# A change to a kernel

A Trainium2 kernel in Tile. Each change is traced through the code before it is run; then its result is given, and at the end why.

## The inputs

From the reference program:

~~~python
D_MODEL = 1024
BATCH = 1
SEQ = 1024
DEPTH = 1
CHUNK = 64
PLE_DIM = 256
N_MIXERS = 3
LN_EPS = 1e-5
DEEPNORM_ALPHA = (2 * DEPTH) ** 0.25
DEEPNORM_BETA = (8 * DEPTH) ** -0.25
A_HEADS = 4
A_DK = D_MODEL // 8
A_DV = D_MODEL // 4
A_CONV = 4
B_HEADS = 4
B_DK = D_MODEL // 8
B_DV = D_MODEL // 4
B_RANK = 16
B_TAU = 16.0
C_EXPAND = 128
C_HEADS = D_MODEL // C_EXPAND
C_DV = D_MODEL // C_HEADS
N_EXPERTS = 16
N_GROUPS = 4
EXPERTS_PER_GROUP = N_EXPERTS // N_GROUPS
TOP_K = 2
D_EXPERT = D_MODEL // 2
N_A = (DEPTH + N_MIXERS - 1) // N_MIXERS
N_B = (DEPTH + N_MIXERS - 2) // N_MIXERS
N_C = DEPTH // N_MIXERS
A_PROJ = 2 * A_HEADS * A_DK + 2 * A_HEADS * A_DV + 2 * A_HEADS
B_PROJ = 2 * B_HEADS * B_DK + 2 * B_HEADS * B_DV + B_RANK
C_PROJ = 2 * C_HEADS * C_EXPAND + 2 * C_HEADS * C_DV
kernel_name = 'hybrid_mlstm_gla_hgrn2_moe_trunk'
~~~

The reference program's inputs, by name, type and shape:

~~~text
x: float32 [1, 1024, 1024]
p: float32 [1, 1, 1024, 256]
ln1_g: float32 [1, 1024]
ln1_b: float32 [1, 1024]
ln2_g: float32 [1, 1024]
ln2_b: float32 [1, 1024]
mlstm_w_in: float32 [1, 1024, 3080]
mlstm_conv: float32 [1, 4, 1024]
mlstm_gate_b: float32 [1, 8]
mlstm_norm_g: float32 [1, 1024]
mlstm_w_out: float32 [1, 1024, 1024]
gla_w_in: float32 [0, 1024, 3088]
gla_w_a2: float32 [0, 16, 512]
gla_b_a: float32 [0, 512]
gla_norm_g: float32 [0, 1024]
gla_w_out: float32 [0, 1024, 1024]
hgrn_w_in: float32 [0, 1024, 4096]
hgrn_lb: float32 [1, 1024]
hgrn_norm_g: float32 [0, 1024]
hgrn_w_out: float32 [0, 1024, 1024]
router_w: float32 [1024, 16]
router_b: float32 [16]
exp_w_gate: float32 [1, 16, 1024, 512]
exp_w_up: float32 [1, 16, 1024, 512]
exp_w_down: float32 [1, 16, 512, 1024]
ple_w_proj: float32 [1, 256, 1024]
ple_w_gate: float32 [1, 1024, 1024]
~~~

## The kernel

This version passes the check below. Parts that the changes do not touch are left out, as marked.

~~~python
import math
from contextlib import ExitStack
import numpy as np
import concourse.bacc as bacc
import concourse.bass as bass
import concourse.tile as tile
from concourse import mybir
from concourse.bass_utils import run_bass_kernel_spmd
F32 = mybir.dt.float32
F32R = mybir.dt.float32r
BF = mybir.dt.bfloat16
I32 = mybir.dt.int32
AF = mybir.ActivationFunctionType
ALU = mybir.AluOpType
AX = mybir.AxisListType
PSUM = bass.MemoryType.PSUM
DRAM = bass.MemoryType.DRAM
T = 1024
D = 1024
NT = T // 128
ND = D // 128
H = 4
DK = 128
DV = 256
NE = 16
# ... lines 26 to 31 left out
BIG = 1.0e38
NMINI = 9
OVER = 128 * NE + 64 * NMINI
NOVER = 16
ORDER = [r for p in zip(range(NMINI), range(NMINI, NE)) for r in p] + list(range(NE - NMINI, NMINI))
POOL_SHARE = 4
def trunk(ctx, tc, io, out):
    nc = tc.nc
    V, S, G, PE, SP = nc.vector, nc.scalar, nc.gpsimd, nc.tensor, nc.sync
    def pool(name, bufs=1, **kw):
# ... lines 42 to 44 left out
    def split(hi, lo, src, eng=None):
        S.activation(hi, src, AF.Copy)
        (eng or V).tensor_tensor(lo, src, f32(hi), op=ALU.subtract)
    def product(ps, terms, start=True, stop=True):
        n = len(terms)
        for i, (a, b) in enumerate(terms):
            PE.matmul(ps, a, b, start=start and i == 0, stop=stop and i == n - 1)
    const = ctx.enter_context(pool("const"))
    dram = ctx.enter_context(tc.tile_pool(name="dram", bufs=1, space=DRAM))
    num_d = dram.tile([NT, 128, H, DV], F32, name="num_d")
    sig_d = dram.tile([NT, 128, H, DV], F32, name="sig_d")
    row_d = dram.tile([2, H, T], F32, name="row_d")
    x1_d = dram.tile([T, D], F32, name="x1_d")
    y_d = dram.tile([OVER + 128 * NOVER, D], F32, name="y_d")
    cm = const.tile([128, 3, 128], F32, name="cm")
    ident, tri, mpos = cm[:, 0], cm[:, 1], cm[:, 2]
    identr = const.tile([128, 128], F32R, name="identr")
    onec = const.tile([128, 4], F32, name="onec")
    epsc = const.tile([128, 1], F32, name="epsc")
    SPC = const.tile([128, H, NT, 4], F32, name="spc")
    den, ssq, hs, flo = (SPC[:, :, :, i] for i in range(4))
    rt = const
    slot = rt.tile([128, 2, NT], I32, name="slot")
    wtk = rt.tile([128, 2, NT], F32, name="wtk")
    val = rt.tile([128, NE, NT], F32, name="val")
    slf = rt.tile([128, 2, NT], F32, name="slf")
    rid = rt.tile([128, NE], I32, name="rid")
    trips = rt.tile([128, 1], I32, name="trips")
    obase = rt.tile([128, NE], F32, name="obase")
    oend = rt.tile([128, NE], F32, name="oend")
    c16 = rt.tile([128, 2, NE], F32, name="c16")
    io16, io16r = c16[:, 0], c16[:, 1]
    slots1 = rt.tile([128, 192], BF, name="slots1")
    tokid = rt.tile([128, NT, 2], BF, name="tokid")
    pcol = rt.tile([128, 1], F32, name="pcol")
    trb = rt.tile([128, 2, 128], BF, name="trb")
# ... lines 81 to 88 stand in the diff
        S.dma_start(c16, io["c16"].to_broadcast([128, 2, NE]))
        S.dma_start(pcol, io["pcol"])
        S.dma_start(s192, io["s192"].to_broadcast([128, 192]))
        S.dma_start(tk0, io["tokid"])
        S.dma_start(rb, io["rb"].to_broadcast([128, NE]))
# ... lines 94 to 100 stand in the diff
        wpool = pa.enter_context(pool("wA"))
        pmm = pa.enter_context(pool("pmm", bufs=3, space=PSUM))
        pr = ExitStack()
        rp = pr.enter_context(pool("rec", bufs=2, side="right"))
# ... lines 105 to 111 stand in the diff
        XL = [xpool.tile([128, ND, 512], F32R, name=f"xl{i}") for i in range(2)]
        def load_x(half, k2):
            raw = rp.tile([128, T], F32, name="xr", tag="qk", bufs=4)
            SP.dma_start(raw, io["xt"][half, k2])
            for k in (2 * k2, 2 * k2 + 1):
                split(XH[half][:, k], XL[half][:, k], raw[:, 512 * (k % 2):512 * (k % 2) + 512])
        def load_w(src, n):
            raw = wpool.tile([128, 1056], F32, name="wr", tag="wr", bufs=3)[:, :n]
            SP.dma_start(raw, src)
            hi = wpool.tile([128, 1056], F32R, name="wh", tag="wh", bufs=4)[:, :n]
            lo = wpool.tile([128, 1056], F32R, name="wl", tag="wl", bufs=4)[:, :n]
            split(hi, lo, raw)
            return hi, lo
        QK = {}
        def qk_units(*us, first=False):
            w, z = {}, {}
            for u in us:
                w[u] = [p.rearrange("p (k c) -> p k c", k=ND) for p in load_w(io["wqk"][u], ND * 128)]
                z[u] = rp.tile([128, T + 3], F32, name="z")
                G.memset(z[u][:, 0:3], 0.0)
            for half in range(2):
                ps = {u: pmm.tile([128, 512], F32, name="mm") for u in us}
                for k in range(ND):
                    if first and k % 2 == 0:
                        load_x(half, k // 2)
                    for u in us:
                        wh, wl = w[u]
                        product(ps[u], [(wh[:, k], XH[half][:, k]), (wh[:, k], XL[half][:, k]),
                                        (wl[:, k], XH[half][:, k])], k == 0, k == ND - 1)
                for u in us:
                    S.activation(z[u][:, 3 + 512 * half:515 + 512 * half], ps[u], AF.Copy)
            for u in us:
                a = rp.tile([128, T], F32, name="qk", tag="qk", bufs=4)
# ... lines 145 to 153 left out
        def vo_product(ps, w, t):
            half, o = divmod(t, 4)
            for k in range(ND):
                wh, wl = w[k // 4]
                xh = XH[half][:, k, 128 * o:128 * o + 128]
                xl = XL[half][:, k, 128 * o:128 * o + 128]
# ... lines 160 to 162 left out
        zg = rp.tile([128, NT, 2 * H], F32, name="zg", bufs=1)
        def v_unit(h):
            n = 264 if h == 0 else 256
            w = vo_weights(io["wv0"] if h == 0 else io["wv"][h - 1], n)
            for t in range(NT):
                ps = pmm.tile([128, 512], F32, name="mm")
                vo_product(ps[:, :n], w, t)
                vh = rp.tile([128, 258], F32R, name="vh", bufs=9)
                vl = rp.tile([128, 258], F32R, name="vl", bufs=9)
                split(vh[:, :256], vl[:, :256], ps[:, :256])
                G.tensor_copy(vh[:, 256:258], onec[:, 0:2])
                G.tensor_copy(vl[:, 256:258], onec[:, 1:3])
# ... lines 175 to 186 left out
        g4 = lambda name: rp.tile([128, NT, H], F32, name=name, bufs=1)
        li, lf, nlf, acol, bcol, wks = (g4(n) for n in ("li", "lf", "nlf", "acol", "bcol", "wks"))
        bc = rp.tile([128, H, 3, NT], F32, name="bc", bufs=1)
        decay = rp.tile([128, H, NT], F32, name="decay", bufs=1)
        def gates():
            V.tensor_tensor(zg, zg, gbias[:, None, :].to_broadcast([128, NT, 2 * H]), op=ALU.add)
# ... lines 193 to 196 left out
            S.activation(ex, ex, AF.Exp)
            S.activation(ex, ex, AF.Ln, bias=1.0)
            V.tensor_scalar(lf, fg, 0.0, None, op0=ALU.min)
            V.tensor_tensor(lf, lf, ex, op=ALU.subtract)
            V.tensor_scalar(nlf, lf, -1.0, None, op0=ALU.mult)
            M = rp.tile([128, NT, 128], F32, name="M", tag="wt", bufs=2)[:H]
            mm = rp.tile([H, 3, NT], F32, name="mrow", bufs=1)
            mx = rp.tile([H, NT + 1], F32, name="mst", bufs=1)
            V.memset(mx[:, 0:1], 0.0)
            pt = psm.tile([128, 128], F32, name="sm")
            for c in range(NT):
                PE.matmul(pt[:H, c:c + 1], lf[:, c], onec[:, 0:1], start=True, stop=True)
            V.tensor_copy(mm[:, 1], pt[:H, :NT])
            br = [pmm.tile([128, 512], F32, name="mm") for _ in range(2)]
            for c in range(NT):
                o = br[c // 4][:H, 128 * (c % 4):128 * (c % 4) + 128]
                PE.matmul(o, li[:, c], ident, start=True, stop=False)
                PE.matmul(o, nlf[:, c], tri, start=False, stop=True)
            for c in range(NT):
                brow = rp.tile([H, 128], F32, name="brow")
                V.tensor_copy(brow, br[c // 4][:H, 128 * (c % 4):128 * (c % 4) + 128])
                V.tensor_tensor_scan(M[:, c], brow, brow, mx[:, c:c + 1], op0=ALU.max, op1=ALU.max)
                V.tensor_tensor(mx[:, c + 1:c + 2], M[:, c, 127:128], mm[:, 1, c:c + 1], op=ALU.add)
            V.tensor_copy(mm[:, 0], mx[:, :NT])
            V.tensor_copy(mm[:, 2], M[:, :, 127])
            SP.dma_start(row_d[0], M.rearrange("h c j -> h (c j)"))
            wi = rp.tile([128, NT, 128], F32, name="wi", tag="wt", bufs=2)[:H]
            V.tensor_tensor(wi, mm[:, 0, :, None].to_broadcast([H, NT, 128]), M, op=ALU.subtract)
            S.activation(wi, wi, AF.Exp)
            SP.dma_start(row_d[1], wi.rearrange("h c j -> h (c j)"))
            pb = psm.tile([128, 128], F32, name="sm")
            for h in range(H):
                PE.matmul(pb[:, 24 * h:24 * h + 24], sel[:, h], mm.rearrange("h a c -> h (a c)"),
                          start=True, stop=True)
            V.tensor_copy(bc.rearrange("p h a c -> p (h a c)"), pb[:, :24 * H])
            pa_ = psm.tile([128, 128], F32, name="sm")
            PE.matmul(pa_[:, :NT * H], tri, lf.rearrange("p c h -> p (c h)"), start=True, stop=True)
            V.tensor_copy(acol.rearrange("p c h -> p (c h)"), pa_[:, :NT * H])
            V.tensor_tensor(bcol, li, acol, op=ALU.subtract)
            pm = psm.tile([128, 128], F32, name="sm")
            for c in range(NT):
                PE.transpose(pm[:, H * c:H * c + H], M[:, c], ident[:H, :H])
            V.tensor_tensor(flo.rearrange("p h c -> p c h"), acol,
                            pm[:, :NT * H].rearrange("p (c h) -> p c h", c=NT), op=ALU.add)
            S.activation(flo, flo, AF.Exp, scale=-1.0)
            V.tensor_tensor(wks, bcol, bc[:, :, 2].rearrange("p h c -> p c h"), op=ALU.subtract)
            S.activation(wks, wks, AF.Exp)
            V.tensor_scalar(wks, wks, KSCALE, None, op0=ALU.mult)
            V.tensor_tensor(decay, bc[:, :, 0], bc[:, :, 2], op=ALU.subtract)
            S.activation(decay, decay, AF.Exp)
# ... lines 247 to 253 stand in the diff
                V.scalar_tensor_tensor(wt[:, c], mb[:, c], bcol[:, c, h:h + 1], mpos,
                                       op0=ALU.subtract, op1=ALU.max)
            S.activation(wt, wt, AF.Exp, scale=-1.0)
            q, kk = QK[2 * h], QK[2 * h + 1]
            C = CH = CL = None
            small = lambda name: rp.tile([128, 128], F32R, name=name)
            for c in range(NT):
                cs = slice(128 * c, 128 * c + 128)
                qh, ql, kh, kl = small("qh"), small("ql"), small("kh"), small("kl")
                split(qh, ql, q[:, cs])
                split(kh, kl, kk[:, cs], G)
                st = psm.tile([128, 128], F32, name="sm")
                product(st, [(kh, qh), (kh, ql), (kl, qh)])
                P = rp.tile([128, 128], F32, name="P")
                V.scalar_tensor_tensor(P, st, KSCALE, wt[:, c], op0=ALU.mult, op1=ALU.mult)
                ph, pl = small("ph"), small("pl")
                split(ph, pl, P)
                vh, vl = VH[h, c], VL[h, c]
                nu = pnu.tile([128, 258], F32, name="nu")
                if c:
                    qs = rp.tile([128, 128], F32, name="qs")
                    G.tensor_tensor(qs, q[:, cs], wb[:, c], op=ALU.mult)
                    sh, sl = small("sh"), small("sl")
                    split(sh, sl, qs, G)
                    product(nu, [(sh, CH), (sh, CL), (sl, CH)], True, False)
                product(nu, [(ph, vh), (ph, vl), (pl, vh)], c == 0, True)
                nb = rp.tile([128, 256], F32, name="nb", bufs=3)
                S.activation(nb, nu[:, :256], AF.Copy)
                SP.dma_start(num_d[c, :, h], nb)
                sq = rp.tile([128, 256], F32, name="sq", bufs=1)
# ... lines 284 to 287 left out
                kn = psm.tile([128, 128], F32, name="sm")
                PE.transpose(kn, kk[:, cs], ident)
                uh, ul = small("uh"), small("ul")
                sc = wks[:, c, h:h + 1]
                S.activation(uh, kn, AF.Copy, scale=sc)
                V.scalar_tensor_tensor(ul, kn, sc, f32(uh), op0=ALU.mult, op1=ALU.subtract)
                U = puu.tile([128, 258], F32, name="U")
                product(U, [(uh, vh), (uh, vl), (ul, vh)])
                Cn = rp.tile([128, 258], F32, name="C")
# ... lines 297 to 301 left out
                CH = rp.tile([128, 258], F32R, name="CH")
                CL = rp.tile([128, 258], F32R, name="CL")
# ... lines 304 to 306 left out
        S.dma_start(gbias, io["gbias"].to_broadcast([128, 2 * H]))
        S.dma_start(sel, io["sel"])
# ... lines 309 to 317 left out
        for h in range(H):
            rec(h)
            if h == 1:
                zt = rp.tile([128, T], F32, name="zt", tag="mb", bufs=1)
                G.memset(zt, 0.0)
# ... lines 323 to 343 left out
        V.tensor_tensor(rd, rd, flo, op=ALU.max)
        V.reciprocal(rd, rd)
        V.tensor_tensor(tmp, rd, rd, op=ALU.mult)
        V.tensor_tensor(tmp, tmp, ssq, op=ALU.mult)
        S.activation(tmp, tmp, AF.Sqrt, bias=epsc, scale=1.0 / DV)
        V.reciprocal(tmp, tmp)
        V.tensor_tensor(hs, rd, tmp, op=ALU.mult)
        WH, WL = [], []
        def load_wout(k):
            raw = wpool.tile([128, 1056], F32, name="wr", tag="wr", bufs=3)[:, :D]
            SP.dma_start(raw, io["wout"][:, k])
            wh = wo.tile([128, D], F32R, name=f"woh{k}")
            wl = wo.tile([128, D], F32R, name=f"wol{k}")
            S.activation(wh, raw, AF.Copy, scale=ng[:, k:k + 1])
            V.scalar_tensor_tensor(wl, raw, ng[:, k:k + 1], f32(wh), op0=ALU.mult, op1=ALU.subtract)
            WH.append(wh)
            WL.append(wl)
# ... lines 361 to 365 left out
        def transposed(p, hi, lo, tagbase):
            res = []
            for i, src in enumerate((hi, lo)):
                dst = p.tile([128, ND, 128], F32R, name=f"{tagbase}{i}")
                for half in range(2):
                    pt = ptr.tile([128, 4, 128], F32R, name="tr")
                    for k in range(4):
                        kk = 4 * half + k
                        PE.transpose(pt[:, k], src[:, 128 * kk:128 * kk + 128], identr)
                    if i == 0:
                        S.activation(dst[:, 4 * half:4 * half + 4], f32(pt), AF.Copy)
                    else:
                        V.tensor_copy(dst[:, 4 * half:4 * half + 4], f32(pt))
                res.append(dst)
            return res
        def mixed(t):
# ... lines 382 to 390 left out
            split(yh, yl, nm.rearrange("p h e -> p (h e)"), G)
# ... lines 392 to 394 left out
    with ExitStack() as pb_:
# ... lines 396 to 403 left out
        S.dma_start(g1, io["ln1_g"].to_broadcast([128, D]))
        S.dma_start(b1, io["ln1_b"].to_broadcast([128, D]))
# ... lines 406 to 416 left out
        def norm1(t, z):
            xr = op.tile([128, D], F32, name="xres")
            SP.dma_start(xr, io["x"][128 * t:128 * t + 128])
            bs = op.tile([128, 2, 6], F32, name="bs")
            for n in range(2):
                ns = slice(512 * n, 512 * n + 512)
                V.scalar_tensor_tensor(z[:, ns], xr[:, ns], ALPHA, PSZ[t, n], op0=ALU.mult, op1=ALU.add)
                V.bn_stats(bs[:, n], z[:, ns])
            mv = op.tile([128, 4], F32, name="mv")
            V.bn_aggr(mv[:, 0:2], bs)
            S.activation(mv[:, 2:3], mv[:, 1:2], AF.Sqrt, bias=epsc)
            V.reciprocal(mv[:, 2:3], mv[:, 2:3])
            V.scalar_tensor_tensor(mv[:, 3:4], mv[:, 0:1], -1.0, mv[:, 2:3], op0=ALU.mult, op1=ALU.mult)
            S.activation(z, z, AF.Identity, bias=mv[:, 3:4], scale=mv[:, 2:3])
            V.tensor_tensor(z, z, g1, op=ALU.mult)
            V.tensor_tensor(z, z, b1, op=ALU.add)
            SP.dma_start(x1_d[128 * t:128 * t + 128], z)
            xh = op.tile([128, D], F32R, name="xh2")
            xl = op.tile([128, D], F32R, name="xl2")
            split(xh, xl, z, G)
            return xh, xl
        def logits(t, x):
            xth, xtl = transposed(op, *x, "xt")
            pl = prt.tile([128, 512], F32, name="pl")
            for k in range(ND):
                product(pl[:32, :128], [(RW[:, k].rearrange("p a e -> p (a e)"), xth[:, k]),
                                        (RZ[:, k].rearrange("p a e -> p (a e)"), xtl[:, k])],
                        k == 0, k == ND - 1)
            lt = op.tile([32, 128], F32, name="lt")
# ... lines 446 to 451 stand in the diff
            for n in range(2):
                ps = pmm.tile([128, 512], F32, name="mm")
                PSZ[t, n] = ps
                project(t, yt, ps, n)
                if n == 0 and t + 1 < NT:
                    ytn = mixed(t + 1)
            yt = ytn
            z = op.tile([128, D], F32, name="zres")
# ... lines 460 to 467 stand in the diff
        pm_ = ExitStack()
        mp = pm_.enter_context(pool("moe", bufs=2, side="right", reuse_waits="tile"))
        pmm = pe_.enter_context(pool("pmm3", bufs=4, space=PSUM, reuse_waits="tile"))
        ptr = pe_.enter_context(pool("ptr3", bufs=3, space=PSUM, reuse_waits="tile"))
        pix = pe_.enter_context(pool("pix3", bufs=1, space=PSUM, reuse_waits="tile"))
        pieces = [0]
        def new_piece():
            return (wp.tile([128, 2048], F32R, name="whi"), wp.tile([128, 2048], F32R, name="wlo"))
        def split_piece(raw, shape, into=None, eng=None):
            hi, lo = into or new_piece()
            pieces[0] += 1
            split(hi, lo, raw, eng or (G if pieces[0] % POOL_SHARE == 0 else V))
            a, b = shape
            return (hi.rearrange("p (a b) -> p a b", a=a), lo.rearrange("p (a b) -> p a b", a=a))
        def load_part(fetch, m, into=(None, None), eng=None):
            res = []
# ... lines 484 to 490 stand in the diff
            for c in range(NT):
                PE.matmul(pi[:width, :2], e[:, c], tokid[:, c], start=c == 0, stop=c == NT - 1)
            idx = mp.tile([128, 1], I32, name="idx", bufs=4)
            idf = mp.tile([128, 2], F32, name="idf", bufs=4)
            V.tensor_copy(idf[:width], pi[:width, :2])
            V.tensor_tensor(idx[:width], idf[:width, 0:1], idf[:width, 1:2], op=ALU.add)
            return idx
        def gather_x(idx, n):
            xg = mp.tile([128, D], F32, name="xg", tag="xg")
            G.indirect_dma_start(out=xg[:n], out_offset=None, in_=x1_d,
                                 in_offset=bass.IndirectOffsetOnAxis(ap=idx[:n, :1], axis=0))
            xh = mp.tile([128, D], F32R, name="xh", bufs=1)
            xl = mp.tile([128, D], F32R, name="xl", bufs=1)
            split(xh[:n], xl[:n], xg[:n])
            return xh, xl
        def tr_full(hi, lo, nk, name):
            res = []
            for i, src in enumerate((hi, lo)):
                dst = mp.tile([128, nk, 128], F32R, name=f"{name}{i}")
                for q in range(nk // 4):
                    pt = ptr.tile([128, 4, 128], F32R, name="tr")
                    for k in range(4):
                        kk = 4 * q + k
                        PE.transpose(pt[:, k], src[:, 128 * kk:128 * kk + 128], identr)
                    if i == 0:
                        S.activation(dst[:, 4 * q:4 * q + 4], f32(pt), AF.Copy)
                    else:
                        V.tensor_copy(dst[:, 4 * q:4 * q + 4], f32(pt))
                res.append(dst)
            return res
        def tr_mini(hi, lo, nk, name):
            dst = mp.tile([128, nk, 128], F32R, name=name, bufs=1)
            for q in range(nk // 4):
                pt = ptr.tile([128, 4, 128], F32R, name="tr")
                for k in range(4):
                    kk = 4 * q + k
                    for i, src in enumerate((hi, lo)):
                        PE.transpose(pt[:, k, 64 * i:64 * i + 64], src[:64, 128 * kk:128 * kk + 128],
# ... lines 529 to 532 left out
        def first_full(x, w):
            ps = pmm.tile([128, 512], F32, name="mm")
            xh, xl = x
            for k in range(ND):
                wh, wl = w[k // 4]
                product(ps, [(xh[:, k], wh[:, k % 4]), (xh[:, k], wl[:, k % 4]),
                             (xl[:, k], wh[:, k % 4])], k == 0, k == ND - 1)
            return ps
# ... lines 541 to 546 left out
        def fold(ps, dst):
            t = mp.tile([64, 512], F32, name="fold", bufs=1)
            S.activation(t, ps[64:], AF.Copy)
            V.tensor_tensor(dst, ps[:64], t, op=ALU.add)
        def hidden(g, u, n):
            sg = mp.tile([128, DE], F32, name="sg", bufs=1)
            S.activation(sg[:n], g[:n], AF.Silu)
            V.tensor_tensor(sg[:n], sg[:n], u[:n], op=ALU.mult)
            hh = mp.tile([128, DE], F32R, name="hh", bufs=1)
            hl = mp.tile([128, DE], F32R, name="hl", bufs=1)
            split(hh[:n], hl[:n], sg[:n])
            return hh, hl
        def full_out(h, w, dst):
            hh, hl = h
            yo = mp.tile([128, D], F32, name="yo")
# ... lines 562 to 570 left out
        def mini_out(h, w, dst):
            yo = mp.tile([128, D], F32, name="yo")
            for n in range(2):
                ps = pmm.tile([128, 512], F32, name="mm")
                ns = slice(512 * n, 512 * n + 512)
                for k in range(NF):
                    wh, wl = w[k // 2]
                    product(ps, [(h[:, k], wh[:, k % 2, ns]), (h[:, k], wl[:, k % 2, ns])],
                            k == 0, k == NF - 1)
                fold(ps, yo[:64, ns])
            dst(yo)
        W3 = (io["eg"], io["eu"], io["ed"])
        FETCH, IDX, X, XM, WG, WU, WD, EM = ({} for _ in range(8))
        mini = lambda i: ORDER[i] < NMINI
        def fetcher(r):
            ev = SP.value_load(rid[0:1, ORDER[r]:ORDER[r] + 1], min_val=0, max_val=NE - 1)
            def fetch(raw, m, half):
                SP.dma_start(raw, W3[m][bass.ds(ev, 1), half].rearrange("o p f -> (o p) f"))
            FETCH[r] = fetch
        def mark(r):
            width = 192 if mini(r) else 128
            e = mp.tile([128, NT, 192], BF, name="e")
            for c in range(NT):
                V.tensor_scalar(e[:, c, :width], slots1[:, :width], val[:, ORDER[r], c:c + 1], None, op0=ALU.is_equal)
            EM[r] = e
        def locate(r):
            e = EM[r]
            i0 = find_tokens(e[:, :, :128], 128)
            X[r] = gather_x(i0, 128)
            if mini(r):
                IDX[r] = find_tokens(e[:, :, 128:192], 64)
        def turn(r):
            X[r] = tr_full(*X[r], ND, "xt")
            if mini(r):
                XM[r] = gather_x(IDX[r], 64)
        def turn_mini(r):
            if mini(r):
                XM[r] = tr_mini(*XM[r], ND, "xm")
        def ffirst(r, m, w):
            return first_full(X[r], w)
        def mfirst(r, m, w, name):
            if not mini(r):
                return None
            s_ = mp.tile([64, DE], F32, name=name, bufs=1)
            fold(first_mini(XM[r], w), s_)
            return s_
        def extra_piece(src, shape):
            raw = wp.tile([128, 2048], F32, name="wraw", bufs=4)
            SP.dma_start(raw, src)
            return split_piece(raw, shape)
        def embed_part(i):
            return [extra_piece(io["pgw"][2 * i + j], (2, D)) for j in range(2)]
        last = NE - 1
        first_slot = lambda i: 128 * ORDER[i] + 64 * min(ORDER[i], NMINI)
        space = [mp.tile([128, D], F32, name="yo") for _ in range(2)]
        used = [0, 0]
        def carve(*shape):
            n = math.prod(shape)
            j = 0 if used[0] + n <= D else 1
# ... lines 630 to 774 stand in the diff
            V.tensor_tensor(ohb[:, 0], ohb[:, 0], io16, op=ALU.mult)
            ef = mp.tile([128, 4], F32, name="ef", bufs=1)
            V.tensor_reduce(ef[:, 0:1], ohb[:, 0], axis=AX.X, op=ALU.add)
            wi = mp.tile([128, 4], I32, name="wi", bufs=1)
            for j in range(2):
# ... lines 780 to 786 stand in the diff
            V.tensor_copy(svb, sv)
            e2 = mp.tile([128, 2, NT, 128], BF, name="e2", tag="xg")
            for k in range(2):
                V.tensor_tensor(e2[:, k], slots1[:, None, :128].to_broadcast([128, NT, 128]),
                                svb[:, k, :, None].to_broadcast([128, NT, 128]), op=ALU.is_equal)
            V.tensor_tensor(e2[:, 0], e2[:, 0], e2[:, 1], op=ALU.add)
            idx = find_tokens(e2[:, 0], 128)
            x = tr_full(*gather_x(idx, 128), ND, "xt")
            def fetch(raw, m, half):
                src = W3[m].rearrange("e i p f -> (e i p) f")
                G.indirect_dma_start(out=raw, out_offset=None, in_=src,
                                     in_offset=bass.IndirectOffsetOnAxis(ap=wi[:, half:half + 1], axis=0))
            own = [new_piece() for _ in range(2)]
            g = first_full(x, load_part(fetch, 0, own))
            u = first_full(x, load_part(fetch, 1, own))
            h = tr_full(*hidden(g, u, 128), NF, "ht")
            full_out(h, load_part(fetch, 2, own), lambda yo: G.indirect_dma_start(
                out=y_d, out_offset=bass.IndirectOffsetOnAxis(ap=wi[:, 2:3], axis=0),
# ... lines 805 to 812 stand in the diff
                fetcher(r + 1)
                turn(r + 1)
            u = first_full(X[r], WU[r])
            hf = hidden(g, u, 128)
            um = mfirst(r, 1, WU[r], "us")
            if r < last:
                WG[r + 1] = load_part(FETCH[r + 1], 0)
            else:
                pwt = extra_piece(io["ppw"], (2, D))
                pxt = extra_piece(io["pt"], (2, D))
            WD[r] = load_part(FETCH[r], 2)
            WU[r + 1] = load_part(FETCH[r + 1], 1) if r < last else embed_part(0)
            if r + 2 < NE:
                mark(r + 2)
            if r < last:
                g = first_full(X[r + 1], WG[r + 1])
            hf = tr_full(*hf, NF, "ht")
            if mini(r):
                hm = tr_mini(*hidden(gm, um, 64), NF, "hm")
            if r < last:
                turn_mini(r + 1)
            if r + 2 < NE:
                locate(r + 2)
            b0 = first_slot(r)
            full_out(hf, WD[r], lambda yo: SP.dma_start(y_d[b0:b0 + 128], yo))
            if r < last:
                gm = mfirst(r + 1, 0, WG[r + 1], "gs")
            if mini(r):
                mini_out(hm, WD[r], lambda yo: SP.dma_start(y_d[b0 + 128:b0 + 192], yo[:64]))
        pm_.close()
        op = pe_.enter_context(pool("fin", bufs=2, side="right", reuse_waits="tile"))
        WE = WU[NE] + embed_part(1)
        PP = []
        for t in range(NT):
            if t % 2 == 0:
                pbuf = wp.tile([128, 2, D], F32, name="pbuf", tag="wraw", bufs=4)
            PP.append(pbuf[:, t % 2])
# ... lines 850 to 859 left out
        S.dma_start(g2, io["ln2_g"].to_broadcast([128, D]))
        S.dma_start(b2, io["ln2_b"].to_broadcast([128, D]))
        def norm2(t):
            ts = slice(128 * t, 128 * t + 128)
            y = [op.tile([128, D], F32, name=f"y{k}") for k in range(2)]
            for k in range(2):
                G.indirect_dma_start(out=y[k], out_offset=None, in_=y_d,
                                     in_offset=bass.IndirectOffsetOnAxis(ap=slot[:, k, t:t + 1], axis=0))
# ... lines 868 to 870 left out
            for k in range(2):
                V.scalar_tensor_tensor(z, y[k], wtk[:, k, t:t + 1], z, op0=ALU.mult, op1=ALU.add)
# ... lines 873 to 878 left out
            V.reciprocal(mv[:, 2:3], mv[:, 2:3])
# ... lines 880 to 883 left out
            xh = op.tile([128, D], F32R, name="xh", bufs=1)
            xl = op.tile([128, D], F32R, name="xl", bufs=1)
            split(xh, xl, z, G)
            return z, xh, xl
        def turn2(xh, xl):
            res = []
            for i, src in enumerate((xh, xl)):
                dst = op.tile([128, ND, 128], F32R, name=f"x2t{i}")
                for q in range(2):
                    pt = ptr.tile([128, 4, 128], F32R, name="tr")
                    for k in range(4):
                        kk = 4 * q + k
                        PE.transpose(pt[:, k], src[:, 128 * kk:128 * kk + 128], identr)
# ... lines 897 to 900 left out
                res.append(dst)
            return res
# ... lines 903 to 923 left out
def _layout(x, p, ln1_g, ln1_b, ln2_g, ln2_b, mlstm_w_in, mlstm_conv, mlstm_gate_b, mlstm_norm_g,
# ... lines 925 to 929 left out
    kp = lambda a: a.reshape(ND, 128, a.shape[1]).transpose(1, 0, 2)
# ... lines 931 to 939 left out
    d["wv0"] = kp(np.concatenate([w[:, v0:v0 + DV], w[:, g0:]], axis=1))
# ... lines 941 to 951 left out
    d["cm"] = np.stack([np.eye(128), low, np.where(low, 0.0, 1.0e5)], axis=1)
    d["sel"] = np.eye(H)[:, :, None] * np.ones(128)
# ... lines 954 to 957 left out
    d["tokid"] = np.stack([np.ones((128, 1)) * 128 * np.arange(NT), i[:, None] * np.ones(NT)], axis=2)
    d["rb"] = c(router_b)[None]
# ... lines 960 to 972 left out
def kernel(**inputs):
    arrays = _layout(**inputs)
    nc = bacc.Bacc("TRN2", target_bir_lowering=False, num_devices=1)
    _build(nc, {n: a.shape for n, a in arrays.items()})
    r = run_bass_kernel_spmd(nc, [arrays], core_ids=[0])
    return r.results[0]["out"].reshape(1, T, D)
~~~

## The check

Each version is built for the chip and then run in the instruction-level simulator with its race detector on. The run must end, and the outputs must be finite and agree with the reference within bounds. A version can fail by a data race, a semaphore race, a deadlock, NaN or inf, wrong values, a read of memory that it has not written, or a refusal by the build. The simulator fills memory that was never written with NaN and refuses most reads of bytes that still belong to an earlier tile. Tile gives a tile its slot at its first write; tiles of one tag take their slots in the order in which the code first writes them, while other ready work may be reordered; a deadlock over slots is found when the kernel is built.

## Change 1, to the kernel above

~~~diff
--- before.py
+++ after.py
@@ -81,8 +81,11 @@
     rb = rt.tile([128, NE], F32, name="rb")
     LG = rt.tile([128, NT, NE], F32, name="LG")
     cur = rt.tile([128, 2], F32, name="cur")
-    AB = rt.tile([128, NT, NE], BF, name="AB")
-    ACC = rt.tile([128, NT + 1, NE], BF, name="ACC")
+    SC = rt.tile([128, NT, NE], F32, name="SC")
+    OH = rt.tile([128, 2, NT, NE], F32, name="OH")
+    AB = rt.tile([128, NE, NT], BF, name="AB")
+    AI = rt.tile([128, NE, NT], BF, name="AI")
+    RS = rt.tile([128, NE, NT], BF, name="RS")
     def routing_constants(p):
         s192 = p.tile([128, 1056], F32, name="s192", tag="wr", bufs=3)[:, :192]
         tk0 = p.tile([128, 1056], F32, name="tk0", tag="wr", bufs=3)[:, :2 * NT].rearrange("p (c i) -> p c i", c=NT)
@@ -94,7 +97,10 @@
         V.tensor_copy(slots1, s192)
         V.tensor_copy(tokid, tk0)
         V.tensor_tensor(trb[:, 0], tri, ident, op=ALU.subtract)
+        V.tensor_scalar(trb[:, 0], trb[:, 0], 1.0, None, op0=ALU.subtract)
         V.memset(trb[:, 1], 1.0)
+        V.memset(RS, 1.0)
+        V.memset(RS[:, :, 0:1], 0.0)
     pw = ExitStack()
     with ExitStack() as pa:
         xpool = pa.enter_context(pool("xT"))
@@ -105,7 +111,7 @@
         psm = pr.enter_context(pool("psm", bufs=2, space=PSUM, side="right"))
         pnu = pr.enter_context(pool("pnu", bufs=2, space=PSUM, side="right"))
         puu = pr.enter_context(pool("puu", bufs=1, space=PSUM, side="right"))
-        sel = rp.tile([H, H, 128], F32, name="sel", bufs=1)
+        sel = rp.tile([128, NT, 128], F32, name="sel", tag="wb", bufs=2)[:H, :H]
         taps = rp.tile([128, 2 * H, 4], F32, name="taps", bufs=1)
         gbias = rp.tile([128, 2 * H], F32, name="gbias", bufs=1)
         XH = [xpool.tile([128, ND, 512], F32R, name=f"xh{i}") for i in range(2)]
@@ -247,7 +253,7 @@
         def rec(h):
             mb = rp.tile([128, NT, 128], F32, name="mb", bufs=1)
             SP.dma_start(mb.rearrange("p c j -> p (c j)"), row_d[0, h][None, :].to_broadcast([128, T]))
-            wb = rp.tile([128, NT, 128], F32, name="wb", bufs=2)
+            wb = rp.tile([128, NT, 128], F32, name="wb", tag="wb", bufs=2)
             SP.dma_start(wb.rearrange("p c j -> p (c j)"), row_d[1, h][None, :].to_broadcast([128, T]))
             wt = rp.tile([128, NT, 128], F32, name="wt", tag="wt", bufs=2)
             for c in range(NT):
@@ -446,6 +452,49 @@
             V.tensor_copy(lt, pl[:32, :128])
             PE.matmul(pl[:, 256:256 + NE], lt, st2, start=True, stop=True)
             V.tensor_copy(LG[:, t], pl[:, 256:256 + NE])
+        def select(c0, c1):
+            n = c1 - c0
+            tt = V.tensor_tensor
+            tmp_ = lambda *sh: op.tile([128, *sh], F32, name=f"sel{len(tmps)}_{n}", bufs=1)
+            tmps = []
+            def new(*sh):
+                t = tmp_(*sh)
+                tmps.append(t)
+                return t
+            over = lambda a, k: a[:, :, None].to_broadcast([128, n, k])
+            flat = lambda a: a.rearrange("p c g -> p (c g)")
+            lg, sc = LG[:, c0:c1], SC[:, c0:c1]
+            bm, sm, sl = new(n), new(n), new(n, NE)
+            V.tensor_reduce(bm, lg, axis=AX.X, op=ALU.max)
+            tt(sc, lg, over(bm, NE), op=ALU.subtract)
+            S.activation(sc, sc, AF.Exp)
+            V.tensor_reduce(sm, sc, axis=AX.X, op=ALU.add)
+            V.reciprocal(sm, sm)
+            tt(sc, sc, over(sm, NE), op=ALU.mult)
+            tt(sl, sc, rb[:, None, :].to_broadcast([128, n, NE]), op=ALU.add)
+            s4 = sl.rearrange("p c (g i) -> p (c g) i", i=4)
+            gmx, gmn = new(n * 4, 2), new(n * 4, 2)
+            tt(gmx, s4[:, :, 0:4:2], s4[:, :, 1:4:2], op=ALU.max)
+            tt(gmn, s4[:, :, 0:4:2], s4[:, :, 1:4:2], op=ALU.min)
+            t1, t2, t3 = new(n, 4), new(n, 4), new(n, 4)
+            tt(flat(t1), gmx[:, :, 0], gmx[:, :, 1], op=ALU.min)
+            tt(flat(t2), gmn[:, :, 0], gmn[:, :, 1], op=ALU.max)
+            tt(flat(t3), gmx[:, :, 0], gmx[:, :, 1], op=ALU.max)
+            tt(t1, t1, t2, op=ALU.max)
+            tt(t1, t3, t1, op=ALU.add)
+            def first_max(o, a, k):
+                V.tensor_reduce(bm, a, axis=AX.X, op=ALU.max)
+                tt(o, a, over(bm, k), op=ALU.is_equal)
+                tt(o, o, io16r[:, None, :k].to_broadcast([128, n, k]), op=ALU.mult)
+                V.tensor_reduce(bm, o, axis=AX.X, op=ALU.max)
+                tt(o, o, over(bm, k), op=ALU.is_equal)
+            first_max(t2, t1, 4)
+            V.tensor_scalar(t2, t2, 1.0, BIG, op0=ALU.subtract, op1=ALU.mult)
+            tt(s4, s4, flat(t2)[:, :, None].to_broadcast([128, n * 4, 4]), op=ALU.add)
+            first_max(OH[:, 0, c0:c1], sl, NE)
+            V.scalar_tensor_tensor(sl, OH[:, 0, c0:c1], -3.0 * BIG, sl, op0=ALU.mult, op1=ALU.add)
+            first_max(OH[:, 1, c0:c1], sl, NE)
+            tt(AB[:, :, c0:c1].rearrange("p e c -> p c e"), OH[:, 0, c0:c1], OH[:, 1, c0:c1], op=ALU.add)
         PSZ = {}
         x1s = None
         for t in range(NT):
@@ -460,8 +509,11 @@
             x1n = norm1(t, z)
             if x1s is not None:
                 logits(t - 1, x1s)
+            if t == NT - 1:
+                select(0, NT - 2)
             x1s = x1n
         logits(NT - 1, x1s)
+        select(NT - 2, NT)
     pw.close()
     with ExitStack() as pe_:
         wp = pe_.enter_context(pool("moew", bufs=6, reuse_waits="tile"))
@@ -484,7 +536,7 @@
             for half in range(2):
                 raw = wp.tile([128, 2048], F32, name="wraw", bufs=4)
                 fetch(raw, m, half)
-                res.append(split_piece(raw, (4, 512) if m < 2 else (2, D), into[half], eng))
+                res.append(split_piece(raw, (4, 512) if m < 2 else (2, D), into[half], eng and eng[half]))
             return res
         def find_tokens(e, width):
             pi = pix.tile([128, 512], F32, name="pi")
@@ -630,145 +682,98 @@
             v = space[j][:, used[j]:used[j] + n]
             used[j] += n
             assert used[j] <= D
-            if len(shape) == 2:
-                v = v.rearrange("p (a b) -> p a b", a=shape[0])
+            if len(shape) > 1:
+                names = "abc"[:len(shape)]
+                v = v.rearrange(f"p ({' '.join(names)}) -> p {' '.join(names)}", **dict(zip(names, shape)))
             return v
-        r3 = lambda: carve(NT, NE)
-        r2 = lambda w=NT: carve(w)
-        def over(a, k=NE):
-            return a[:, :, None].to_broadcast([128, NT, k])
-        def per_e(a):
-            return a[:, None, :].to_broadcast([128, NT, NE])
+        r1 = lambda: carve(NE)
         tt = V.tensor_tensor
-        mx, sm = r2(), r2()
-        sc, sel_ = r3(), r3()
-        V.tensor_reduce(mx, LG, axis=AX.X, op=ALU.max)
-        tt(sc, LG, over(mx), op=ALU.subtract)
-        S.activation(sc, sc, AF.Exp)
-        V.tensor_reduce(sm, sc, axis=AX.X, op=ALU.add)
-        V.reciprocal(sm, sm)
-        tt(sc, sc, over(sm), op=ALU.mult)
-        tt(sel_, sc, per_e(rb), op=ALU.add)
-        s4 = sel_.rearrange("p c (g i) -> p (c g) i", i=4)
-        gmx, gmn = carve(NT * 4, 2), carve(NT * 4, 2)
-        tt(gmx, s4[:, :, 0:4:2], s4[:, :, 1:4:2], op=ALU.max)
-        tt(gmn, s4[:, :, 0:4:2], s4[:, :, 1:4:2], op=ALU.min)
-        t1, t2 = carve(NT, 4), carve(NT, 4)
-        flat = lambda a: a.rearrange("p c g -> p (c g)")
-        tt(flat(t1), gmx[:, :, 0], gmx[:, :, 1], op=ALU.min)
-        tt(flat(t2), gmn[:, :, 0], gmn[:, :, 1], op=ALU.max)
-        tt(t1, t1, t2, op=ALU.max)
-        tt(flat(t2), gmx[:, :, 0], gmx[:, :, 1], op=ALU.max)
-        tt(t1, t2, t1, op=ALU.add)
-        bm = r2()
-        def first_max(a, k):
-            o = carve(NT, k)
-            V.tensor_reduce(bm, a, axis=AX.X, op=ALU.max)
-            tt(o, a, over(bm, k), op=ALU.is_equal)
-            tt(o, o, io16r[:, None, :k].to_broadcast([128, NT, k]), op=ALU.mult)
-            V.tensor_reduce(bm, o, axis=AX.X, op=ALU.max)
-            tt(o, o, over(bm, k), op=ALU.is_equal)
-            return o
-        og = first_max(t1, 4)
-        og16 = og[:, :, :, None].to_broadcast([128, NT, 4, 4])
-        four = lambda a: a.rearrange("p c (g i) -> p c g i", i=4)
-        msk = r3()
-        V.tensor_copy(four(msk), og16)
-        tt(sel_, sel_, msk, op=ALU.mult)
-        V.tensor_scalar(msk, msk, 1.0, BIG, op0=ALU.subtract, op1=ALU.mult)
-        tt(sel_, sel_, msk, op=ALU.add)
-        oh1 = first_max(sel_, NE)
-        V.scalar_tensor_tensor(flat(sel_), flat(oh1), -3.0 * BIG, flat(sel_), op0=ALU.mult, op1=ALU.add)
-        oh2 = first_max(sel_, NE)
-        ab = AB
-        tt(ab, oh1, oh2, op=ALU.add)
-        pref = pix.tile([128, 512], F32, name="pi")[:, :NT * NE].rearrange("p (c e) -> p c e", c=NT)
+        flat = lambda a: a.rearrange("p a b -> p (a b)")
+        over_e = lambda a: a[:, None, :].to_broadcast([128, NT, NE])
+        rows = lambda a: a[:, :, None].to_broadcast([128, NE, NE])
+        cols = lambda a: a[:, None, :].to_broadcast([128, NE, NE])
+        incl = AI
+        V.tensor_tensor_scan(flat(incl), flat(RS), flat(AB), 0.0, op0=ALU.mult, op1=ALU.add)
         cntp = pmm.tile([128, 512], F32, name="mm")[:, :NE]
-        acc = ACC
-        V.memset(acc[:, 0], 0.0)
-        for c in range(NT):
-            tt(acc[:, c + 1], acc[:, c], ab[:, c], op=ALU.add)
-        PE.matmul(flat(pref), trb[:, 0], flat(ab), start=True, stop=False)
-        PE.matmul(flat(pref), trb[:, 1], flat(acc[:, :NT]), start=False, stop=True)
-        PE.matmul(cntp, trb[:, 1], acc[:, NT], start=True, stop=True)
-        scr = r3()
-        for k, oh in enumerate((oh1, oh2)):
-            tt(scr, sc, oh, op=ALU.mult)
-            V.tensor_reduce(wtk[:, k], scr, axis=AX.X, op=ALU.add)
-        den_ = r2()
-        tt(den_, wtk[:, 0], wtk[:, 1], op=ALU.add)
-        V.reciprocal(den_, den_)
-        tt(wtk, wtk, den_[:, None, :].to_broadcast([128, 2, NT]), op=ALU.mult)
-        cnt, key, rank, cap, base, ob = (r2(NE) for _ in range(6))
+        prefp = pix.tile([128, 512], F32, name="pi")[:, :NT * NE]
+        PE.matmul(cntp, trb[:, 1], incl[:, :, NT - 1], start=True, stop=True)
+        PE.matmul(prefp, trb[:, 0], flat(AB), start=True, stop=False)
+        PE.matmul(prefp, trb[:, 1], flat(incl), start=False, stop=True)
+        pref = prefp.rearrange("p (e c) -> p c e", c=NT)
+        cnt, key, rank, cap, base, ob, idr, exc, osl, dlt, zero16 = (r1() for _ in range(11))
+        big = carve(NE, NE)
+        big2 = carve(NE, NE)
         V.tensor_copy(cnt, cntp)
         V.scalar_tensor_tensor(key, cnt, 16.0, io16r, op0=ALU.mult, op1=ALU.add)
-        big = carve(NE, NE)
-        rows = lambda a: a[:, :, None].to_broadcast([128, NE, NE])
-        cols = lambda a: a[:, None, :].to_broadcast([128, NE, NE])
         tt(big, cols(key), rows(key), op=ALU.is_gt)
         V.tensor_reduce(rank, big, axis=AX.X, op=ALU.add)
-        tt(big, cols(rank), rows(io16), op=ALU.is_equal)
-        tt(big, big, cols(io16), op=ALU.mult)
-        idr = r2(NE)
-        V.tensor_reduce(idr, big, axis=AX.X, op=ALU.add)
+        V.tensor_scalar(cap, rank, float(NMINI), 64.0, op0=ALU.is_lt, op1=ALU.mult)
+        tt(big2, cols(rank), rows(io16), op=ALU.is_equal)
+        V.tensor_scalar(cap, cap, 128.0, None, op0=ALU.add)
+        tt(big2, big2, cols(io16), op=ALU.mult)
+        fit, v1 = carve(NT, NE), carve(NT, NE)
+        tt(fit, pref, over_e(cap), op=ALU.is_lt)
+        V.tensor_reduce(idr, big2, axis=AX.X, op=ALU.add)
+        V.scalar_tensor_tensor(v1, pref, 1.0, fit, op0=ALU.add, op1=ALU.mult)
         V.tensor_copy(rid, idr)
+        pk, qk = carve(2, NT, NE), carve(2, NT, NE)
+        va, rk = carve(2, NT), carve(2, NT)
+        both = lambda a: a[:, None].to_broadcast([128, 2, NT, NE])
+        for k in range(2):
+            tt(qk[:, k], OH[:, k], over_e(rank), op=ALU.mult)
+            tt(pk[:, k], OH[:, k], v1, op=ALU.mult)
+        V.tensor_reduce(rk, qk, axis=AX.X, op=ALU.add)
+        V.tensor_reduce(va, pk, axis=AX.X, op=ALU.add)
+        vk = pk.rearrange("p k c e -> p k (c e)").rearrange("p k (e c) -> p k e c", c=NT)
+        for k in range(2):
+            tt(vk[:, k], rk[:, k, None, :].to_broadcast([128, NE, NT]),
+               io16[:, :, None].to_broadcast([128, NE, NT]), op=ALU.is_equal)
+        for k in range(2):
+            tt(vk[:, k], vk[:, k], va[:, k, None, :].to_broadcast([128, NE, NT]), op=ALU.mult)
+        tt(val, vk[:, 0], vk[:, 1], op=ALU.add)
         fetcher(0)
-        WG[0] = load_part(FETCH[0], 0, eng=G)
-        V.tensor_scalar(cap, rank, float(NMINI), 64.0, op0=ALU.is_lt, op1=ALU.mult)
-        V.tensor_scalar(cap, cap, 128.0, None, op0=ALU.add)
+        mark(0)
+        locate(0)
+        WG[0] = load_part(FETCH[0], 0, eng=(G, V))
         V.tensor_scalar(base, rank, float(NMINI), 64.0, op0=ALU.min, op1=ALU.mult)
         V.scalar_tensor_tensor(base, rank, 128.0, base, op0=ALU.mult, op1=ALU.add)
-        exc = r2(NE)
         tt(exc, cnt, cap, op=ALU.subtract)
-        ob8 = carve(NE, 8)
+        ob8 = big[:, :, :8]
         thr = carve(8)
         V.tensor_scalar(thr, io16[:, :8], 128.0, None, op0=ALU.mult)
         tt(ob8, exc[:, :, None].to_broadcast([128, NE, 8]), thr[:, None, :].to_broadcast([128, NE, 8]),
            op=ALU.is_gt)
         V.tensor_reduce(ob, ob8, axis=AX.X, op=ALU.add)
-        zero16 = r2(NE)
         V.memset(zero16, 0.0)
         V.tensor_tensor_scan(oend, ob, zero16, 0.0, op0=ALU.add, op1=ALU.add)
         tt(obase, oend, ob, op=ALU.subtract)
         V.tensor_copy(trips, oend[:, NE - 1:NE])
-        osl, dlt = r2(NE), r2(NE)
         V.scalar_tensor_tensor(osl, obase, 128.0, cap, op0=ALU.mult, op1=ALU.subtract)
         V.tensor_scalar(osl, osl, float(OVER), None, op0=ALU.add)
         tt(dlt, base, osl, op=ALU.subtract)
-        fit, smat = r3(), sel_
-        tt(fit, pref, per_e(cap), op=ALU.is_lt)
-        tt(smat, pref, per_e(osl), op=ALU.add)
-        tt(scr, fit, per_e(dlt), op=ALU.mult)
-        tt(smat, smat, scr, op=ALU.add)
-        v1 = msk
-        V.scalar_tensor_tensor(flat(v1), flat(pref), 1.0, flat(fit), op0=ALU.add, op1=ALU.mult)
-        vk = carve(NE, NT)
-        va = carve(2, NT)
-        rk = r2()
-        for k, oh in enumerate((oh1, oh2)):
-            tt(scr, smat, oh, op=ALU.mult)
-            V.tensor_reduce(slf[:, k], scr, axis=AX.X, op=ALU.add)
-            tt(scr, v1, oh, op=ALU.mult)
-            V.tensor_reduce(va[:, k], scr, axis=AX.X, op=ALU.add)
-            tt(scr, oh, per_e(rank), op=ALU.mult)
-            V.tensor_reduce(rk, scr, axis=AX.X, op=ALU.add)
-            o = vk if k == 0 else big[:, :, :NT]
-            tt(o, rk[:, None, :].to_broadcast([128, NE, NT]), io16[:, :, None].to_broadcast([128, NE, NT]),
-               op=ALU.is_equal)
-            tt(o, o, va[:, k, None, :].to_broadcast([128, NE, NT]), op=ALU.mult)
-        tt(val, vk, big[:, :, :NT], op=ALU.add)
+        smat = v1
+        tt(smat, pref, over_e(osl), op=ALU.add)
+        tt(fit, fit, over_e(dlt), op=ALU.mult)
+        tt(smat, smat, fit, op=ALU.add)
+        for k in range(2):
+            tt(qk[:, k], OH[:, k], smat, op=ALU.mult)
+        V.tensor_reduce(slf, qk, axis=AX.X, op=ALU.add)
         V.tensor_copy(slot, slf)
+        for k in range(2):
+            tt(qk[:, k], OH[:, k], SC, op=ALU.mult)
+        V.tensor_reduce(wtk, qk, axis=AX.X, op=ALU.add)
+        wsum = carve(NT)
+        tt(wsum, wtk[:, 0], wtk[:, 1], op=ALU.add)
+        V.reciprocal(wsum, wsum)
+        tt(wtk, wtk, wsum[:, None, :].to_broadcast([128, 2, NT]), op=ALU.mult)
         V.memset(cur, 0.0)
         V.memset(cur[:, 0:1], float(OVER - 1))
-        mark(0)
-        locate(0)
         turn(0)
-        WU[0] = load_part(FETCH[0], 1, eng=G)
+        WU[0] = load_part(FETCH[0], 1, eng=(V, G))
         mark(1)
-        turn_mini(0)
         n_over = nc.values_load(trips[0:1, 0:1], min_val=0, max_val=NOVER)
         with tc.If(n_over > 0), tc.For_i(0, n_over):
-            ohb = mp.tile([128, 2, NE], F32, name="ohb", bufs=1)
+            ohb = mp.tile([128, 2, NE], F32, name="ohb", tag="ohb", bufs=1)
             V.tensor_scalar(ohb[:, 0], obase, cur[:, 1:2], None, op0=ALU.is_le)
             V.tensor_scalar(ohb[:, 1], oend, cur[:, 1:2], None, op0=ALU.is_gt)
             V.tensor_tensor(ohb[:, 0], ohb[:, 0], ohb[:, 1], op=ALU.mult)
@@ -780,7 +785,7 @@
                 V.tensor_scalar(ef[:, 1:2], ef[:, 0:1], 2.0, float(j), op0=ALU.mult, op1=ALU.add)
                 V.scalar_tensor_tensor(wi[:, j:j + 1], ef[:, 1:2], 128.0, pcol, op0=ALU.mult, op1=ALU.add)
             V.scalar_tensor_tensor(wi[:, 2:3], cur[:, 0:1], 1.0, pcol, op0=ALU.add, op1=ALU.add)
-            sv = mp.tile([128, 2, NT], F32, name="sv", bufs=1)
+            sv = mp.tile([128, 2, NE], F32, name="sv", tag="ohb", bufs=1)[:, :, :NT]
             V.tensor_scalar(sv, slf, cur[:, 0:1], None, op0=ALU.subtract)
             V.tensor_scalar(sv, sv, 0.0, 129.0, op0=ALU.max, op1=ALU.min)
             svb = mp.tile([128, 2, NT], BF, name="svb", bufs=1)
@@ -805,8 +810,9 @@
                 in_=yo, in_offset=None))
             V.tensor_scalar(cur[:, 0:1], cur[:, 0:1], 128.0, None, op0=ALU.add)
             V.tensor_scalar(cur[:, 1:2], cur[:, 1:2], 1.0, None, op0=ALU.add)
+        g = first_full(X[0], WG[0])
+        turn_mini(0)
         locate(1)
-        g = first_full(X[0], WG[0])
         gm = mfirst(0, 0, WG[0], "gs")
         for r in range(NE):
             if r < last:
~~~

### Trace

1. The diff, hunk by hunk.
 - Constants: SC, OH, AI and RS are new; AB becomes [128, NE, NT]; ACC goes.
 - `routing_constants`: `trb[:, 0]` gets a further minus 1; RS is 1.0, with 0.0 at c = 0.
 - `sel` moves to tag "wb", bufs=2, shared with `wb` in `rec`.
 - `select(c0, c1)` is added in the router phase, called for (0, 6) and (6, 8).
 - `load_part` takes a pair of engines.
 - The routing arithmetic is rewritten: `carve` over two "yo" tiles, prefix in "pi" (PSUM, bufs=1), `mark(0)` and `locate(0)` earlier.
 - `turn_mini(0)` moves from before the overflow loop to after it; `g = first_full(X[0], WG[0])` moves ahead of `locate(1)`.
 - `sv` shares tag "ohb" with `ohb`.

2. Prefix algebra. `tri` serves as `PE.matmul(pa_[:, :NT * H], tri, ...)` for an inclusive sum, so tri[k, p] = 1 for k <= p. `trb[:, 0]` becomes 0 for k < p and -1 otherwise. The scan gives incl[e, c] = RS*state + AB, reset at c = 0. The ones matmul over `incl` gives all tokens of chunks 0..c; the `trb[:, 0]` matmul removes those of chunk c with k >= p. At c = 0, p = 0 the result is 0; at c = 7 it is chunks 0..6 plus the earlier rows. All BF values are integers of magnitude at most 8, so exact. The count is `incl[:, :, NT - 1]` summed. The arithmetic holds.

3. Is anything read in `select` before it is written? At t = 7, `logits(6, ...)` has been traced, so LG holds chunks 0..6 and select(0, 6) reads 0..5. After the loop `logits(7)` precedes select(6, 8). `sc` is SC's own slice, and OH and AB slices cover 0..5 and then 6..7. `rb` and `io16r` are filled in `routing_constants`, whose call is not printed. `tmp_` reads `tmps` only when called, after it is bound. The mask (t2 - 1)*BIG leaves -1e38 on losing groups, and -3e38 remains finite.

4. `sel` in tag "wb": it is filled by `S.dma_start(sel, io["sel"])` and read in `gates`. wb for h = 0 takes the other slot; wb for h = 1 waits for `sel`'s last matmul, which belongs to `gates` and needs no `rec` result. No cycle.

5. Carve offsets, in elements. Eleven r1 make 176; big and big2 bring 688; fit and v1 bring 944. pk (256) would pass 1024, so pk and qk take 0..512 of the second tile. va 960, rk 976, thr 984, wsum 992. Both asserts hold. `vk` overwrites pk after `va` has been reduced; `ob8` overwrites big after `rank`; `smat` overwrites v1 after pk. Each is a tracked V access.

6. Operands: `fit`, `v1` and `smat` each take a single PSUM input (`pref`), within the limit of one that the Trainium skill gives for VectorE. GpSimd's halves of the WG[0] and WU[0] splits read SBUF raw tiles only. The matmul outputs are 128 and 16 fp32 columns, inside a bank.

7. "pi" has bufs=1, and `locate(0)` now comes before `tt(smat, pref, over_e(osl), op=ALU.add)`, the last reader of `prefp`. Does `find_tokens` block its own release? Its matmul waits for `smat`. `smat` needs osl, obase, cap and v1, all made from cnt and rank on V; none of them reads idx, xg or e. Other ready work may move ahead, so `smat` is placed and the slot comes free. This costs time but closes no cycle.

8. `sv` in tag "ohb": within a trip, the last printed read of `ohb` is `V.tensor_reduce(ef[:, 0:1], ohb[:, 0], ...)`, before `sv`. The next `ohb` waits for `svb`'s copy. No cycle.

9. The moved `turn_mini(0)`. ORDER[0] = 0 < 9, so `mini(0)` is true. Writers of mp's "xh" and "xl", both `bufs=1`, in code order:
 - tile 1: `gather_x(i0, 128)` in `locate(0)`, read by `tr_full` in `turn(0)`;
 - tile 2: `XM[r] = gather_x(IDX[r], 64)` in `turn(0)`, read last by `XM[r] = tr_mini(*XM[r], ND, "xm")` in `turn_mini(0)`;
 - tile 3: `x = tr_full(*gather_x(idx, 128), ND, "xt")` inside `tc.For_i(0, n_over)`.
 Before the change `turn_mini(0)` stood ahead of the loop and freed tile 2. Now it follows the loop, so tile 3's first write, inside the loop, waits for a reader placed after it.

10. Can that reader be hoisted above the loop, as `smat` was above `locate(0)`? `tr_mini` writes `ptr.tile([128, 4, 128], F32R, name="tr")`. The loop body's `tr_full` and `hidden` path also write "tr" tiles, earlier in code order. Tiles of one tag are first written in code order, so `tr_mini`'s "tr" tiles come after the loop's. The loop's "tr" tiles read tile 3 of "xh". So tile 3 waits for tile 2's release, which waits for `tr_mini`'s transposes, which wait for the loop's "tr", which waits for tile 3. The If block is also scheduled as one unit, so nothing outside can be interleaved into its body.

11. Does a zero `n_over` avoid it? Slots are given at build for the traced instructions whatever the run-time count is, so the body's tile 3 asks for its slot in any case. With one slot per tag there is no second home. The cycle remains.

12. Remaining places. X[0]'s "xt" tiles have two slots, so the loop's own pair fits. Six "whi" slots hold WG[0], WU[0] and `own`. "xg" has two slots and its earlier tiles are consumed by their splits. The steady loop calls `turn_mini(r + 1)` before `locate(r + 2)`, so "xh" alternates properly there. Space sums cannot be formed from the printed lines; growth is about 1.8 KiB in constants.

13. Weighing: the routing arithmetic and the "pi" reuse close. The single "xh"/"xl" slot held by XM[0] across the overflow loop does not close, and it depends on no data or timing. The forecast is that the build finds a slot deadlock.

Verdict before the run: it deadlocks (chance of passing: 6 in 100).

### Result

The version deadlocked.

~~~text
DeadlockException: Deadlock detected!
Tile e_6842 (needed by I-6843, InstTensorScalarPtr from kernel.py::646) is waiting for a slot of tag 'e' (without tag= or offset=, a tile's tag is its name) of pool 'moe' (bufs=2); all of that tag's slots are held by e_6113, e_6575.
Tile xh_6188 (needed by I-6136, BassTileConditionalBlock from kernel.py::775) is waiting for a slot of tag 'xh' (without tag= or offset=, a tile's tag is its name) of pool 'moe' (bufs=1); all of that tag's slots are held by xh_6097.
If the tiles on a line above must be live at the same time, raise bufs= for their tag or give some of them another tag.
  line 982, in kernel: _build(nc, {n: a.shape for n, a in arrays.items()})
  line 977, in _build: with tile.TileContext(nc, schedule_with_timeline_sim=True) as tc, ExitStack() as ctx:
~~~

## Trying a fix

Steps 9 to 11 hold: xh_6188 is the overflow body's gather, needed by conditional block I-6136; xh_6097 is XM[0]'s. e_6842 likely waits behind that block, through `locate(1)`. The patch puts `turn_mini(0)` ahead of the block again; a second "xh" slot would cost space.

~~~diff
--- before.py
+++ after.py
@@ -772,4 +772,5 @@
         WU[0] = load_part(FETCH[0], 1, eng=(V, G))
         mark(1)
+        turn_mini(0)
         n_over = nc.values_load(trips[0:1, 0:1], min_val=0, max_val=NOVER)
         with tc.If(n_over > 0), tc.For_i(0, n_over):
@@ -812,5 +813,4 @@
             V.tensor_scalar(cur[:, 1:2], cur[:, 1:2], 1.0, None, op0=ALU.add)
         g = first_full(X[0], WG[0])
-        turn_mini(0)
         locate(1)
         gm = mfirst(0, 0, WG[0], "gs")
~~~

With `tr_mini` ahead of the block, XM[0]'s "xh" and "xl" are read out before the body asks for them, and its "tr" tiles come before the body's. `first_full(X[0], WG[0])` stays ahead of `locate(1)` as the change wanted. No tile or slot is added. What remains is a second fault that the build error hid: the new prefix arithmetic or the shared "ohb" tag; the trace found both sound. Chance of passing: 87 in 100.

The patched version passed the check.

The run confirms that reading XM[0] out before the overflow block clears both waits; the patched version was not run on a chip. The patch cures the fault and undoes one move of the change: `tr_mini` of XM[0] stands ahead of the loop again. `first_full(X[0], WG[0])` keeps its place before `locate(1)`. A second slot would be needed for "xl" as well as "xh". No run tested a hunk alone.

## Why change 1 failed

A slot comes free only after the last use of its tile, and a conditional block is scheduled as one unit. If the body asks for a slot of a tag and every slot is held by tiles written before the block, one of the holding tiles must have its last use before the block; a use that can only be scheduled after the block closes a cycle. Before the change, `turn_mini(0)` stood ahead of the block and ended XM[0]'s life there. The change put it after the block, and its "tr" tiles, which must be first written after the body's, kept it there.

On a chip. The build stops while the instructions are being ordered, so no program exists and nothing reaches a chip.

The trace in hindsight. Steps 9 and 10 decided it, and both hold. The message confirms the `xh` wait but does not name `tr`.

Step 7 says "osl, obase, cap and v1, all made from cnt and rank". False for v1: the code makes it from `pref` and `fit`. None of these reads `idx`, so the step's conclusion holds, and the patched version, with the same `pi` order, settles that doubt.

Step 12 says "about 1.8 KiB in constants": 512 + 1024 + 256 + 256 - 288 is 1760 bytes, 1.72 KiB. Step 6 says that GpSimd's halves of the splits "read SBUF raw tiles only"; `split` has them read `f32(hi)` as well, which also lies in SBUF, so the step's conclusion holds.

The trace did not foresee the `e` line. Step 3 rested on the unprinted call of `routing_constants`.

To carry over. When a consumer is moved past a conditional block or loop, list the tiles whose last use is now in it. For each, check whether the body asks for the same tag with too few other slots free by then, and whether another shared tag or a dependency keeps the consumer behind the body.
